# A change to a kernel

A Trainium2 kernel in Tile. Each change is traced through the code before it is run; then its result is given, and at the end why.

## The inputs

From the reference program:

~~~python
D_MODEL = 1024
BATCH = 1
SEQ = 512
DEPTH = 2
GRID_W = 64
N_MEM = 256
HEAD_DIM = 64
N_BRANCH = 4
BRANCH_WIDTH = D_MODEL // N_BRANCH
IN_WIDTH = 9 * BRANCH_WIDTH
RET_HEADS = BRANCH_WIDTH // HEAD_DIM
RET_CHUNK = 128
ROPE_THETA = 10000.0
POOL_WINDOWS = (2, 4, 8, 16)
POOL_GROUPS = len(POOL_WINDOWS)
POOL_GROUP_DIM = BRANCH_WIDTH // POOL_GROUPS
NA_HEADS = BRANCH_WIDTH // HEAD_DIM
NA_WIN_ROWS = 8
NA_WIN_COLS = 16
NA_QBLOCK_COLS = 16
NA_KBLOCK_COLS = 2 * NA_QBLOCK_COLS
MEM_HEADS = BRANCH_WIDTH // HEAD_DIM
FF_HIDDEN = -(-8 * D_MODEL // (3 * 256)) * 256
NEG_INF = -1e30
EPS = 1e-6
MEM_LEN = 256
NORM_EPS = 1e-6
BLOCK = 128
SWA_HEADS = 8
SWA_KV_HEADS = 2
SWA_WINDOW = 128
MLA_HEADS = 8
MLA_Q_RANK = 384
MLA_KV_RANK = 256
MLA_NOPE_DIM = 64
MLA_ROPE_DIM = 32
MLA_V_DIM = 64
A_Q = SWA_HEADS * HEAD_DIM
A_KV = SWA_KV_HEADS * HEAD_DIM
EVEN_IN = A_Q + 2 * A_KV + MLA_Q_RANK + MLA_KV_RANK + MLA_ROPE_DIM
DIL_HEADS = D_MODEL // HEAD_DIM
X_HEADS = 4
def setup_inputs(seed=0):
    out = dict(first_inputs(seed))
    for name, value in second_inputs(seed + 1).items():
        if name != "x":
            out[name + "_2"] = value
    return out
def setup_inputs(seed=0):
    import zlib
    import numpy as np
    out = dict(_drawn_inputs(seed))
    spreads = {}
    factors = {'norm_mem_g': 8.0,
     'ret_norm_g': 6.57,
     'pool_scale': 4.115,
     'na_q_norm_g': 8.0,
     'na_k_norm_g': 8.0,
     'na_rpb': 8.0,
     'mem_q_norm_g': 8.0,
     'mem_k_norm_g': 8.0,
     'norm_ffn_g': 2.91,
     'l0_mix_norm_2': 8.0,
     'l0_sinks_2': 64.0,
     'l0_q_norm_2': 8.0,
     'l0_kv_norm_2': 8.0,
     'l0_x_norm_2': 8.0,
     'l0_mem_norm_2': 8.0,
     'l0_ffn_norm_2': 8.0,
     'l1_mix_norm_2': 8.0,
     'l1_x_norm_2': 8.0,
     'l1_mem_norm_2': 8.0,
     'l1_ffn_norm_2': 25.116,
     'final_norm_2': 7.848}
    for name, (base, spread) in spreads.items():
        noise = np.random.default_rng([zlib.crc32(name.encode()), seed]).standard_normal(out[name].shape)
        drawn = base * np.exp(spread * noise) if base else spread * noise
        out[name] = __import__('jax').numpy.asarray(drawn.astype(out[name].dtype))
    for name, factor in factors.items():
        out[name] = (out[name] * factor).astype(out[name].dtype)
    return out
~~~

## The kernel

This version passes the check below. Parts that the changes do not touch are left out, as marked.

~~~python
from contextlib import ExitStack
import numpy as np
import concourse.bass as bass
import concourse.tile as tile
from concourse import mybir
from concourse._compat import with_exitstack
F32 = mybir.dt.float32
F32R = mybir.dt.float32r
I32 = mybir.dt.int32
AF = mybir.ActivationFunctionType
OP = mybir.AluOpType
PSUM = bass.MemoryType.PSUM
DRAM = bass.MemoryType.DRAM
D = 1024
S = 512
# ... lines 16 to 21 left out
def shape_constants():
# ... lines 23 to 29 left out
    small = ("ident", "blk2", "ones", "zero", "inv64", "sgn64", "inv32", "sgn32", "invw0", "edge0", "invw1", "edge1", "namask")
# ... lines 31 to 69 left out
    c = {k: c[k] for k in small + tuple(k for k in c if k not in small)}
# ... lines 71 to 76 left out
WIDE = ("acc", "S", "O")
# ... lines 78 to 81 left out
def weave(main, fill, rate, lead=0.0):
    due = lead
    for _ in main:
        due += rate
        while due >= 1.0:
            due -= 1.0
            next(fill, None)
def chain(*parts):
    for g in parts:
        yield from (g() if callable(g) else g)
# ... lines 92 to 95 left out
def some(gen, n):
    for _ in range(n):
        next(gen, None)
        yield
# ... lines 100 to 102 left out
def pipeline(pairs):
    prev = None
    for p, pair in enumerate(pairs):
        if p == 0 and pair.prep:
            pair.prep()
            yield
        for i in range(pair.n):
            state = pair.first(i)
            yield
            if prev:
                prev[0].second(*prev[1:])
                if prev[1] == prev[0].n - 1:
                    prev[0].done()
                yield
            prev = (pair, i, state)
            if i == 2 and p + 1 < len(pairs) and pairs[p + 1].prep:
                pairs[p + 1].prep()
    prev[0].second(*prev[1:])
    prev[0].done()
    yield
class Net:
    def __init__(self, ctx, tc, a):
# ... lines 125 to 128 left out
        self.wp = en(name="wp", bufs=3)
# ... lines 130 to 132 left out
        self.gp = en(name="gp", bufs=8)
        self.tabp = en(name="tabp", bufs=2)
        self.sm = en(name="sm", bufs=4)
        self.dr = en(name="dr", bufs=1, space=DRAM)
        self.ps = en(name="ps", bufs=2, space=PSUM)
        self.X = [self.xp.tile([128, 512], F32, name=f"x{k}") for k in range(KT)]
        self.H = [(self.xp.tile([128, 512], F32R, name=f"hh{k}"), self.xp.tile([128, 512], F32R, name=f"hl{k}"))
# ... lines 140 to 155 left out
    def psum(self, tag, shape=(128, 512), dt=F32):
        bufs = {"acc": 2, "S": 2, "T": 2, "O": 2}[tag]
        return self.ps.tile(list(shape), dt, name=f"p_{tag}", tag=tag, bufs=bufs)
    def t(self, shape=(128, 512), name="tmp"):
        return self.tmp.tile(list(shape), F32, name=name, tag="tmp")
    def at(self, shape=(128, 512), name="at"):
        return self.act.tile(list(shape), F32, name=name, tag="a")
    def small(self, w, name, dt=F32, bufs=None):
        return self.sm.tile([128, w], dt, name=name, tag=name, bufs=bufs or (1 if w > 64 else 4))
    def gains(self, *which):
        nc, a = self.nc, self.a
        start = [("norm_mix_g", 16), ("norm_mem_g", 16), ("l0_mix_norm_2", 8), ("l1_mix_norm_2", 8)]
        first = [("norm_ffn_g", 16), ("ret_norm_g", 4), ("pool_scale", 4)]
        heads = ["na_q_norm_g", "na_k_norm_g", "mem_q_norm_g", "mem_k_norm_g"]
        second = [(f"l{l}_{k}_norm_2", 8) for l in range(2) for k in ("x", "mem", "ffn")]
        second += [("final_norm_2", 8), ("l0_q_norm_2", 3), ("l0_kv_norm_2", 2)]
        for g, rows in [{0: (0, start), 1: (1, first), 2: (2, second)}[n] for n in which]:
            st = self.tmp.tile([128, 128], F32, name="gst", tag="tmp")
            r = 0
            for k, n in rows:
                src = a[k].rearrange("l d -> (l d)") if len(a[k].shape) == 2 else a[k]
                nc.sync.dma_start(out=st[r:r + n], in_=src.rearrange("(r c) -> r c", c=128))
                self.gain[k] = (g, r)
                r += n
            if g == 1:
                for k in heads:
                    nc.sync.dma_start(out=st[r:r + 2].rearrange("p (b c) -> p b c", b=2),
                                      in_=a[k].rearrange("l (o c) -> l o c", o=1).to_broadcast([2, 2, 64]))
                    self.gain[k] = (g, r)
                    r += 2
            pt = self.psum("T")
            nc.tensor.transpose(pt[:, :r], st[:r], self.ident[:r, :r])
            t = self.const.tile([128, r], F32, name=f"gain{g}")
            nc.vector.tensor_copy(t, pt[:, :r])
            for k, (gg, o) in list(self.gain.items()):
                if gg == g and isinstance(o, int):
                    self.gain[k] = (gg, t[:, o:])
    def vec(self, name, n, l=0):
        return self.gain[name][1][:, n * l:n * l + n]
    def split(self, src, scale=None, hi=None, lo=None):
        nc = self.nc
        n = src.shape[-1]
        if hi is None:
            hi = self.act.tile([128, n], F32R, name="ah", tag="a")
            lo = self.act.tile([128, n], F32R, name="al", tag="a")
        if scale is None:
            nc.scalar.copy(hi, src)
            nc.vector.tensor_tensor(out=lo, in0=src, in1=hi.bitcast(F32), op=OP.subtract)
        else:
            nc.scalar.activation(out=hi, in_=src, func=AF.Copy, scale=scale)
            nc.vector.scalar_tensor_tensor(out=lo, in0=src, scalar=scale, in1=hi.bitcast(F32),
                                           op0=OP.mult, op1=OP.subtract)
        return hi, lo
    def chunk(self, src, kt, n):
        nc = self.nc
        with self.tc.high_priority(offset=AHEAD):
            st = self.wp.tile([128, kt, n], F32, name="ws", tag="ws", bufs=2)
# ... lines 213 to 218 left out
        wh = self.wp.tile([128, kt, n], F32R, name="wh", tag="wh")
# ... lines 220 to 225 left out
        wh, wl = w
# ... lines 227 to 230 left out
    def proj(self, *args, **kw):
        run(self.proj_steps(*args, **kw))
    def proj_steps(self, hs, W, c0, ncols, evac, n=512, tags=("acc",)):
        K = len(hs)
        for g in range(0, ncols, 256):
# ... lines 236 to 238 left out
            ps = [self.psum(tags[self.group % len(tags)]) for _ in range(nt)]
            for k0 in range(0, K, 4):
                kt = min(4, K - k0)
                w = self.chunk([(W[k0 * 128:(k0 + kt) * 128, c0 + g:c0 + g + gw], 0)], kt, gw)
                for j in range(nt):
# ... lines 244 to 249 left out
                    yield
    def proj_tok(self, *args, **kw):
        run(self.proj_tok_steps(*args, **kw))
    def proj_tok_steps(self, hs, ws, n, toks, evac, tags=("acc",)):
        nc = self.nc
        K = len(hs)
        if callable(ws):
            ws = ws()
        for i, t0 in enumerate(toks):
            self.group += 1
            ps = self.psum(tags[self.group % len(tags)])
# ... lines 261 to 270 left out
            yield
    def chunks(self, W, r0, K, c0, n):
        out = []
        for k0 in range(0, K, 4):
            kt = min(4, K - k0)
            w = self.chunk([(W[r0 + k0 * 128:r0 + (k0 + kt) * 128, c0:c0 + n], 0)], kt, n)
            out.append((w[0], w[1], kt))
        return out
    def rsqrt(self, src, w, scale, out=None, fast=False):
        nc = self.nc
        v, g = nc.vector, nc.vector if fast else nc.gpsimd
        a = self.small(w, "rs_a")
        y = self.small(w, "rs_y") if out is None else out
        t = self.small(w, "rs_t")
        it = self.small(w, "rs_i", I32)
        v.tensor_scalar(out=a, in0=src, scalar1=scale, scalar2=EPS, op0=OP.mult, op1=OP.add)
# ... lines 287 to 298 left out
    def norm_stats(self, acc, dim, name, want_bc=True):
        nc = self.nc
        ps = self.psum("T")
# ... lines 302 to 305 left out
    def spread(self, r, name):
        nc = self.nc
        pb = self.psum("T")
# ... lines 309 to 311 left out
        R = self.tabp.tile([128, 512], F32, name="R_" + name, tag="R", bufs=3)
        nc.scalar.copy(R, pb)
        return R
    def prep(self, k, g, start=False):
# ... lines 316 to 318 left out
        if g is not None:
            self.split(self.X[k], g[:, k:k + 1], *self.H[k])
# ... lines 321 to 326 left out
        if g is None:
            gf = self.vec("final_norm_2", 8)
# ... lines 329 to 331 left out
    def head_stats(self, sq, nt, r):
        ss = self.small(nt, "hd_ss")
# ... lines 334 to 339 left out
    def proj_heads_steps(self, out, hs, W, c0, toks, rt=None):
        nc = self.nc
        sq = [None]
        def evac(i, ps):
            s = 1.0 if rt is None else rt[:, i:i + 1]
            if i % 2 == 0:
                out.append(self.at((128, 2, 256), name="hz"))
                sq[0] = self.t((128, 2, 256), name="hsq")
            nc.scalar.activation(out=out[-1][:, i % 2], in_=ps, func=AF.Copy, scale=s)
            nc.scalar.activation(out=sq[0][:, i % 2], in_=ps, func=AF.Square, scale=s)
            if i % 2 == 1:
                r = self.small(8, "hd_r")
# ... lines 352 to 354 left out
        yield from self.proj_tok_steps(hs, lambda: self.chunks(W, 0, 8, c0, 256), 256, toks, evac)
    def feature_major(self, tiles, c):
        pt = self.psum("T")
# ... lines 358 to 375 left out
    def stack_k(self, src, g=None, gp=False, out=None):
        nc = self.nc
        out = out or [self.stack_tile(src.shape[-1], gp) for _ in range(4)]
        for b in range(2):
            p = slice(64 * b, 64 * b + 64)
            t = out[b]
            for d in (b, 1 - b):
# ... lines 383 to 385 left out
                else:
                    nc.scalar.activation(out=o, in_=src[p], func=AF.Copy, scale=g[p])
# ... lines 388 to 401 left out
    def rope(self, ps, C, Sn, out):
        nc = self.nc
        u = self.t(name="ru")
        for b in range(0, 128, 64):
            nc.scalar.copy(u[b:b + 32], ps[b + 32:b + 64])
            nc.scalar.copy(u[b + 32:b + 64], ps[b:b + 32])
        nc.vector.tensor_tensor(out=u, in0=u, in1=Sn, op=OP.mult)
        c = self.t(name="rc")
        nc.vector.tensor_tensor(out=c, in0=ps, in1=C, op=OP.mult)
        outs = out if isinstance(out, list) else [(out, slice(0, 128), slice(0, 128))]
        for o, d, s in outs:
            nc.vector.tensor_tensor(out=o[d], in0=c[s], in1=u[s], op=OP.add)
    def softmax(self, Sp, n, scale, bias=None, sink=None):
        nc = self.nc
        P = self.pp.tile([128, 512], F32, name="P", tag="P")
        m = self.small(1, "sm_m")
        l = self.small(1, "sm_l")
        if bias is None:
            bias = self.cv["zero"].to_broadcast([128, n])
        nc.vector.tensor_tensor_reduce(out=P[:, :n], in0=Sp, in1=bias, scale=-scale,
                                       scalar=3.0e38 if sink is None else sink[1],
                                       op0=OP.add, op1=OP.min, accum_out=m)
        nc.scalar.activation(out=P[:, :n], in_=P[:, :n], func=AF.Exp, bias=m, scale=-1.0, accum_out=l)
        if sink is not None:
            e = self.small(1, "sm_e")
            nc.scalar.activation(out=e, in_=sink[0], func=AF.Exp, bias=m)
            nc.vector.tensor_tensor(out=l, in0=l, in1=e, op=OP.add)
        r = self.small(1, "sm_r")
# ... lines 430 to 432 left out
    def exps(self, Sp, n, scale, bias, st, c, sink=None):
# ... lines 434 to 436 left out
        nc.vector.tensor_tensor_reduce(out=P[:, :n], in0=Sp, in1=bias, scale=-scale,
                                       scalar=3.0e38 if sink is None else sink,
                                       op0=OP.add, op1=OP.min, accum_out=m[:, c:c + 1])
        nc.scalar.activation(out=P[:, :n], in_=P[:, :n], func=AF.Exp, bias=m[:, c:c + 1], scale=-1.0, accum_out=l[:, c:c + 1])
        return P
    def divide(self, O, st, sinks=()):
# ... lines 443 to 445 left out
        if sinks:
            e = self.small(n, "sm_es")
# ... lines 448 to 451 left out
        r = self.small(n, "sm_rs")
        nc.vector.reciprocal(r, l)
        pb = self.psum("T")
# ... lines 455 to 459 left out
        R = self.t(name="otR")
# ... lines 461 to 463 left out
    def transposes(self, blocks, both=False):
        nc = self.nc
        pt = self.psum("T")
# ... lines 467 to 476 left out
    def causal_pair(self, heads, scale, bias, done, late=False):
# ... lines 478 to 481 left out
        def first(i):
            n = 128 * (i + 1)
            if i == 0:
                st["O"] = self.psum("O")
# ... lines 486 to 488 left out
            for score, _ in st["heads"]:
                Sp = self.psum("S")
                score(Sp, i, n)
                Ps.append(self.softmax(Sp[:, :n], n, scale, bias[:, 512 - n:512]))
# ... lines 493 to 505 left out
    def attend_causal(self, heads, scale, bias, O):
        nc = self.nc
        for i in range(4):
            n = 128 * (i + 1)
            Ps = []
            for score, _ in heads:
                Sp = self.psum("S")
                score(Sp, i, n)
                Ps.append(self.softmax(Sp[:, :n], n, scale, bias[:, 512 - n:512]))
# ... lines 515 to 523 left out
    def load_x(self, x, name, l=0):
        nc = self.nc
        nc.sync.dma_start(out=self.small_cst, in_=self.a["cst"][:, :self.small_width])
        for c in range(4):
            st = self.wp.tile([128, 4, 256], F32, name="xin", tag="ws", bufs=2)
            nc.sync.dma_start(out=st, in_=x[:, 256 * c:256 * c + 256].rearrange("(t p) d -> p t d", p=128))
            if c == 0:
                self.gains(0)
            for kk in range(2):
                pt = self.psum("acc" if kk else "T")
# ... lines 534 to 536 left out
                self.prep(2 * c + kk, self.vec(name, 8, l), True)
    def mem_norm(self, mem, g):
        return self.mem_split(self.mem_rows(mem), g)
    def mem_rows(self, mem):
        nc = self.nc
        st = [self.at((128, 512), name="mem") for _ in range(4)]
        ss = self.small(4, "mem_ss")
        sm = self.small(2, "mem_sm")
# ... lines 545 to 550 left out
        for i in range(4):
            nc.scalar.activation(out=st[i], in_=st[i], func=AF.Copy, scale=r[:, i // 2:i // 2 + 1])
        return st
    def mem_split(self, st, g):
        nc = self.nc
        out = []
        for kk in range(4):
            pt = self.psum("T")
# ... lines 559 to 564 left out
            for b in range(2):
                k = 2 * kk + b
                sl = slice(256 * b, 256 * b + 256)
                self.split(pt[:, sl], g[:, k:k + 1], hi[:, sl], lo[:, sl])
                out.append((hi[:, sl], lo[:, sl]))
        return out
    def residual_steps(self, hs, W, k0, K, scale, g_next, tags=WIDE, m0=0, m1=8):
        nc = self.nc
        def evac(m, ps):
            m += m0
            if scale == 1.0:
                nc.vector.tensor_tensor(out=self.X[m], in0=ps, in1=self.X[m], op=OP.add)
            else:
                nc.vector.scalar_tensor_tensor(out=self.X[m], in0=ps, scalar=scale, in1=self.X[m], op0=OP.mult, op1=OP.add)
# ... lines 579 to 582 left out
        run(self.residual_steps(*args, **kw))
    def ffn(self, Wa, Wg, Wd, g_next, before=None):
        nc = self.nc
        _, R = self.stats()
        for f0, fn in ((0, 8), (8, 8), (16, 6)):
            hid = []
            for p0 in range(0, fn, 2):
                c = (f0 + p0) * 128
                sa = {}
                def evac_a(j, ps):
                    a = self.t(name="fa")
                    nc.vector.tensor_tensor(out=a, in0=ps, in1=R, op=OP.mult)
                    th = self.t(name="ft")
                    nc.scalar.activation(out=th, in_=a, func=AF.Tanh, scale=0.5)
                    nc.vector.scalar_tensor_tensor(out=a, in0=th, scalar=1.0, in1=a, op0=OP.add, op1=OP.mult)
                    nc.gpsimd.tensor_tensor(out=a, in0=a, in1=R, op=OP.mult)
                    sa[j] = a
                def evac_g(j, ps):
                    a = sa[j]
                    nc.vector.tensor_tensor(out=a, in0=ps, in1=a, op=OP.mult)
                    hid.append(self.split(a))
                self.proj(self.H, Wa, c, 256, evac_a, tags=WIDE)
                self.proj(self.H, Wg, c, 256, evac_g, tags=WIDE)
            if f0 == 16 and before is not None:
                before()
            self.residual(hid, Wd, f0, fn, 0.5, g_next if f0 == 16 else False)
    def hybrid(self, l, kv):
        nc, a = self.nc, self.a
        early = callable(kv)
        if not early:
            mk, mv = kv
        rt, R = self.stats()
        Win = a["w_in"][l]
        C, Sn = self.at(name="ropeC"), self.at(name="ropeS")
        o = COFF["cos1"][0]
        nc.sync.dma_start(out=C, in_=a["cst"][:, o:o + 512])
        o = COFF["sin1"][0]
        nc.sync.dma_start(out=Sn, in_=a["cst"][:, o:o + 512])
        nc.vector.tensor_tensor(out=C, in0=C, in1=R, op=OP.mult)
        nc.vector.tensor_tensor(out=Sn, in0=Sn, in1=R, op=OP.mult)
        br = [None] * 8
        rq = [self.at(name=f"rq{j}") for j in range(2)]
        rk = [self.at(name=f"rk{j}") for j in range(2)]
        self.proj(self.H, Win, 0, 256, lambda j, ps: self.rope(ps, C, Sn, rq[j]), tags=WIDE)
        if early:
            kv = kv()
            next(kv)
        self.proj(self.H, Win, 256, 256, lambda j, ps: self.rope(ps, C, Sn, rk[j]), tags=WIDE)
        if early:
            self.gains(1)
            self.head_gains()
            self.decays()
        g_ffn = self.vec("norm_ffn_g", 8, l)
        pscale = self.vec("pool_scale", 2, l)
        nag = self.hg["na"][:, l:l + 1]
        retg = self.hg["ret"][:, 2 * l:2 * l + 2]
        toks = range(0, 512, 128)
        rv = [self.at((128, 2, 256), name=f"rv{j}") for j in range(2)]
        def ev_rv(i, ps):
            nc.scalar.activation(out=rv[i // 2][:, i % 2, :], in_=ps, func=AF.Copy, scale=rt[:, i:i + 1])
        self.proj_tok(self.H, self.chunks(Win, 0, 8, 512, 256), 256, toks, ev_rv, tags=WIDE)
        if early:
            self.rel_bias()
        pooled = []
        def ev_pool(j, ps):
            z = self.ph.tile([128, 544], F32, name="plv", tag="big", bufs=4)
            nc.gpsimd.memset(z[:, 0:16], 0.0)
            nc.gpsimd.memset(z[:, 528:544], 0.0)
            nc.vector.tensor_tensor(out=z[:, 16:528], in0=ps, in1=R, op=OP.mult)
            s = z
            for w in ((2,), (2, 4, 8))[j]:
                nx = self.ph.tile([128, 544], F32, name="pls", tag="big", bufs=4)
                if w == 2:
                    nc.gpsimd.tensor_tensor(out=nx[:, 1:544], in0=s[:, 0:543], in1=s[:, 1:544], op=OP.add)
                else:
                    d = w // 4
                    nc.gpsimd.tensor_tensor(out=nx[:, w // 2:544 - w // 2], in0=s[:, w // 2 - d:544 - w // 2 - d],
                                            in1=s[:, w // 2 + d:544 - w // 2 + d], op=OP.add)
                s = nx
            d = (1, 4)[j]
            o = self.ph.tile([128, 544], F32, name="plo", tag="big", bufs=4)[:, :512]
            nc.gpsimd.tensor_copy(o[0:64], s[0:64, 16:528])
            nc.gpsimd.tensor_tensor(out=o[64:128], in0=s[64:128, 16 - d:528 - d], in1=s[64:128, 16 + d:528 + d], op=OP.add)
            e = self.cv[f"edge{j}"]
            ed = self.small(16, "pled")
            nc.vector.tensor_tensor(out=ed[:, 0:8], in0=o[:, 0:8], in1=e[:, 0:8], op=OP.mult)
            nc.vector.tensor_tensor(out=ed[:, 8:16], in0=o[:, 504:512], in1=e[:, 8:16], op=OP.mult)
            nc.vector.scalar_tensor_tensor(out=o, in0=o, scalar=self.cv[f"invw{j}"], in1=z[:, 16:528], op0=OP.mult, op1=OP.subtract)
            nc.vector.tensor_tensor(out=o[:, 0:8], in0=ed[:, 0:8], in1=z[:, 16:24], op=OP.subtract)
            nc.vector.tensor_tensor(out=o[:, 504:512], in0=ed[:, 8:16], in1=z[:, 520:528], op=OP.subtract)
            pooled.append(o)
        self.proj(self.H, Win, 1024, 256, ev_pool, tags=WIDE)
        nq = self.proj_heads(self.H, Win, 1280, toks, rt)
        if early:
            next(kv)
        nk = self.proj_heads(self.H, Win, 1536, toks, rt)
        nvd = self.dr.tile([512, 256], F32, name=f"nvd{l}", tag=f"nvd{l}")
        def ev_nv(i, ps):
            z = self.t((128, 256), name="nvz")
            nc.scalar.activation(out=z, in_=ps, func=AF.Copy, scale=rt[:, i:i + 1])
            nc.sync.dma_start(out=nvd[128 * i:128 * i + 128, :], in_=z)
        self.proj_tok(self.H, self.chunks(Win, 0, 8, 1792, 256), 256, toks, ev_nv)
        if early:
            mk, mv = finish(kv)
        nv = []
        for cb in range(4):
            cs = min(max(cb * 16 - 8, 0), 32)
            v = self.at((128, 2, 256), name="nvt")
            for ch in range(2):
                for kr in range(4):
# ... lines 693 to 706 stand in the diff
            qs = self.stack_q(rq[hp], gp=True)
            ks = self.stack_k(rk[hp], gp=True)
            O = self.psum("O")
            Gs = []
            for b in range(2):
                h = 2 * hp + b
                G = self.ph.tile([128, 896], F32, name="G", tag="big", bufs=4)
                G2 = self.small(128, "G2")
                lf = self.lg[:, 4 * l + h:4 * l + h + 1]
                nb = self.nlg[:, 8 + 4 * l + h:8 + 4 * l + h + 1]
                mid = slice(384, 512)
                nc.gpsimd.tensor_scalar(out=G[:, mid], in0=dist[:, mid], scalar1=0.0, scalar2=lf, op0=OP.max, op1=OP.mult)
                nc.gpsimd.tensor_scalar(out=G2, in0=dist[:, mid], scalar1=0.0, scalar2=nb, op0=OP.min, op1=OP.mult)
                nc.gpsimd.tensor_tensor(out=G[:, mid], in0=G[:, mid], in1=G2, op=OP.add)
                nc.scalar.activation(out=G[:, mid], in_=G[:, mid], func=AF.Exp)
# ... lines 722 to 727 stand in the diff
                for b in range(2):
                    Sp = self.psum("S")
                    kc = slice(128 * i, 128 * i + 128)
                    nc.tensor.matmul(out=Sp, lhsT=ks[b][:, kc], rhs=qs[b], start=True, stop=False)
                    nc.tensor.matmul(out=Sp, lhsT=ks[2 + b][:, kc], rhs=qs[b], start=False, stop=True)
                    P = self.pp.tile([128, 512], F32, name="RP", tag="P")
                    nc.vector.tensor_tensor(out=P, in0=Sp, in1=Gs[b][:, 384 - 128 * i:896 - 128 * i], op=OP.mult)
                    Ps.append(P)
                for b in range(2):
                    h = 2 * hp + b
                    nc.tensor.matmul(out=O[64 * b:64 * b + 64, :], lhsT=rv[i // 2][:, i % 2, 64 * h:64 * h + 64], rhs=Ps[b],
                                     start=i == 0, stop=i == 3)
            yield
            of = self.t(name="retf")
            nc.scalar.activation(out=of, in_=O, func=AF.Copy, scale=0.125)
            pt = self.psum("T")
            for i in range(4):
                nc.tensor.transpose(pt[:, 128 * i:128 * i + 128], of[:, 128 * i:128 * i + 128], self.ident)
            o = ro[hp] = self.at(name="reto")
            sq = self.t(name="hsq")
            nc.scalar.activation(out=sq, in_=pt, func=AF.Square)
            r = self.small(8, "hd_r")
            self.head_stats(sq.rearrange("p (h c) -> p h c", c=64), 8, r)
            nc.vector.tensor_tensor(out=o.rearrange("p (h c) -> p h c", c=64), in0=pt.rearrange("p (h c) -> p h c", c=64),
                                    in1=r.rearrange("p (h o) -> p h o", o=1).to_broadcast([128, 8, 64]), op=OP.mult)
        def finish_retention(hp):
            o = ro[hp].rearrange("p (i c) -> p i c", i=4)
            for j in range(2):
                nc.vector.tensor_tensor(out=o[:, 2 * j:2 * j + 2], in0=o[:, 2 * j:2 * j + 2],
                                        in1=sg[j][:, :, 128 * hp:128 * hp + 128], op=OP.mult)
            pt = self.feature_major([o[:, 0:2], o[:, 2:4]], 0)
            br[hp] = self.split(pt, retg[:, hp:hp + 1])
            yield
        perm = lambda t: t.rearrange("p (b r c) -> p r b c", b=4, r=8)
        blk = lambda t: t.rearrange("p (r b c) -> p r b c", r=8, b=4)
        def neighbourhood(hp):
            st = {}
            def prep():
                st["q"] = self.stack_q(blk(self.feature_major(nq, hp)), perm, True)
                out = [self.ph.tile([128, 896], F32R, name="nst", tag="big", bufs=4)[:, :512] for _ in range(4)] if hp == 0 else None
                st["k"] = self.stack_k(self.feature_major(nk, hp), nag, True, out)
                st["b"] = []
                for b in range(2):
                    h = 2 * hp + b
                    bt = self.ph.tile([128, 8, 48], F32, name="nab", tag="nab", bufs=2)
# ... lines 773 to 778 left out
            def first(cb):
                if cb == 0:
                    st["O"] = self.psum("O")
# ... lines 782 to 784 left out
                for b in range(2):
                    if cb != 2:
                        bm = self.ph.tile([128, 8, 32], F32, name="bm", tag="bm", bufs=4)
# ... lines 788 to 791 left out
                    Sp = self.psum("S")
# ... lines 793 to 804 left out
            def done():
# ... lines 806 to 809 left out
                br[4 + hp] = (hi, lo)
            return Pair(first, second, done, prep)
        def memory(hp):
            st = {}
            def prep():
                st["q"] = self.stack_q(self.feature_major(mq, hp), gp=True)
            def first(i):
                if i == 0:
                    st["O"] = self.psum("O")
                Ps = []
                for b in range(2):
                    Sp = self.psum("S")[:, :256]
                    self.scores(Sp, st["q"], [t[:, hp] for t in mk], b, slice(128 * i, 128 * i + 128), lambda t: t)
                    Ps.append(self.softmax(Sp, 256, 1.0))
                return Ps
            def second(i, Ps):
                pt = self.transposes([Ps[b][:, 128 * j:128 * j + 128] for j in range(2) for b in range(2)])
                for j in range(2):
                    for b in range(2):
                        h = 2 * hp + b
                        nc.tensor.matmul(out=st["O"][64 * b:64 * b + 64, 128 * i:128 * i + 128], lhsT=mv[:, j, 64 * h:64 * h + 64],
                                         rhs=pt[:, 256 * j + 128 * b:256 * j + 128 * b + 128], start=j == 0, stop=j == 1)
            def done():
                br[6 + hp] = self.split(st["O"])
            return Pair(first, second, done, prep)
        mq, sg = [], [self.at((128, 2, 256), name=f"sg{j}") for j in range(2)]
        def ev_rg(i, ps):
            z = self.t((128, 256), name="rgz")
            s = sg[i // 2][:, i % 2]
            nc.scalar.activation(out=z, in_=ps, func=AF.Copy, scale=rt[:, i:i + 1])
            nc.scalar.activation(out=s, in_=z, func=AF.Tanh, scale=0.5)
            nc.vector.scalar_tensor_tensor(out=s, in0=s, scalar=1.0, in1=z, op0=OP.add, op1=OP.mult)
        Wg, Wb = a["w_gate"][l], a["w_branch"][l]
        xd = self.dr.tile([D, 512], F32, name=f"xd{l}", tag=f"xd{l}")
        for m in range(KT):
            nc.sync.dma_start(out=xd[128 * m:128 * m + 128, :], in_=self.X[m])
        merged = []
        def branch(n, first=False, last=False, tags=WIDE):
            for m in range(0, 8, 2):
                gates = {}
                def ev_gate(j, ps):
                    z = self.t(name="gz")
                    nc.vector.tensor_tensor(out=z, in0=ps, in1=R, op=OP.mult)
                    gt = self.gp.tile([128, 512], F32, name="gate", tag="gate")
                    nc.scalar.activation(out=gt, in_=z, func=AF.Tanh, scale=0.5)
                    gates[j] = gt
                def ev_up(j, ps):
                    acc = self.X[m + j]
                    o = acc if first else gates[j]
                    nc.vector.scalar_tensor_tensor(out=o, in0=gates[j], scalar=1.0, in1=ps, op0=OP.add, op1=OP.mult)
                    if not first:
                        nc.gpsimd.tensor_tensor(out=acc, in0=acc, in1=o, op=OP.add)
                    if last:
                        merged.append(self.split(acc))
                yield from self.proj_steps(self.H, Wg, n * D + m * 128, 256, ev_gate, tags=tags)
# ... lines 865 to 876 stand in the diff
        for m in range(KT):
            nc.sync.dma_start(out=self.X[m], in_=xd[128 * m:128 * m + 128, :])
        self.residual(merged, a["w_out"][l], 0, 8, 0.5, g_ffn)
    def hybrid_kv(self, l):
        nc, a = self.nc, self.a
        st = self.mem_rows(a["mem"][0])
        yield
        mT = self.mem_split(st, self.vec("norm_mem_g", 8, l))
        mk = [self.act.tile([128, 2, 256], F32R, name="mk", tag="a") for _ in range(4)]
        mv = self.at((128, 2, 256), name="mv")
        yield
        Wm = a["w_mem_kv"][l]
        z = self.proj_heads(mT, Wm, 0, range(0, 256, 128))
        self.proj_tok(mT, self.chunks(Wm, 0, 8, 256, 256), 256, range(0, 256, 128),
                      lambda i, ps: nc.scalar.copy(mv[:, i, :], ps))
        for c in range(2):
            self.stack_k(self.feature_major(z, c), self.hg["mem"][:, l:l + 1], out=[t[:, c] for t in mk])
        yield mk, mv
    def cross_kv(self, l):
        nc, a = self.nc, self.a
        kv = {}
        def steps():
            st = self.mem_rows(a["mem_2"][0])
            yield
            mT = self.mem_split(st, self.vec(f"l{l}_mem_norm_2", 8))
            yield
            mk = kv["k"] = [self.at((128, 2, 256), name=f"xk{j}") for j in range(2)]
            mv = kv["v"] = [self.at((128, 2, 256), name=f"xv{j}") for j in range(2)]
            Wkv = a[f"l{l}_w_xkv_2"]
            yield from self.proj_steps(mT, Wkv, 0, 512, lambda j, ps: nc.scalar.copy(mk[j // 2][:, j % 2, :], ps), n=256)
            for c in range(2):
                yield from self.proj_tok_steps(mT, lambda: self.chunks(Wkv, 0, 8, 512 + 256 * c, 256), 256, range(0, 256, 128),
                                               lambda i, ps: nc.scalar.copy(mv[c][:, i, :], ps))
        return steps(), kv
    def positions(self):
        nc = self.nc
        pi = self.tmp.tile([128, 512], I32, name="posi", tag="tmp")
        nc.sync.dma_start(out=pi, in_=self.a["positions_2"].to_broadcast([128, 512]))
        pf = self.t(name="posf")
        nc.vector.tensor_copy(pf, pi)
        out = {}
        two_pi = 2.0 * np.pi
        parts = []
        rest = two_pi
        for bits in (8, 9, 9):
# ... lines 922 to 949 left out
    def scaled_trig(self, nm, R):
        nc = self.nc
        C, Sn = [self.ph.tile([128, 512], F32, name="rope", tag="rope", bufs=4) for _ in range(2)]
        nc.vector.tensor_tensor(out=C, in0=self.trig[nm][0], in1=R, op=OP.mult)
        nc.vector.tensor_tensor(out=Sn, in0=self.trig[nm][1], in1=R, op=OP.mult)
        return C, Sn
# ... lines 956 to 966 left out
    def even(self):
        nc, a = self.nc, self.a
        P = "l0_"
        g_x = self.vec("l0_x_norm_2", 8)
        g_q = self.vec("l0_q_norm_2", 3)
        g_kv = self.vec("l0_kv_norm_2", 2)
        sink = self.small(8, "sink")
        nc.sync.dma_start(out=sink, in_=a["l0_sinks_2"].rearrange("(o h) -> o h", o=1).to_broadcast([128, 8]))
        rt, R = self.stats()
        Win = a["l0_w_in_2"]
        C, Sn = self.scaled_trig("64", R)
        nsink = self.small(8, "nsink")
        nc.vector.tensor_scalar(out=nsink, in0=sink, scalar1=-1.0, scalar2=None, op0=OP.mult)
        ks = []
        vtok, vT = self.at((128, 4, 128), name="swv"), self.t(name="swvT")
        def ev_kv(j, ps):
            if j == 0:
                k2 = [self.t(name="swk") for _ in range(2)]
                self.rope(ps, C, Sn, [(k2[0], slice(0, 64), slice(0, 64)), (k2[0], slice(64, 128), slice(0, 64)),
                                      (k2[1], slice(0, 64), slice(64, 128)), (k2[1], slice(64, 128), slice(64, 128))])
                for t in k2:
                    hi, lo = self.split(t)
# ... lines 989 to 991 left out
        self.proj(self.H, Win, 512, 256, ev_kv, tags=WIDE)
        qt = [self.at(name=f"swq{j}") for j in range(4)]
        def project_q(g, tags):
            return self.proj_steps(self.H, Win, 256 * g, 256, lambda j, ps: self.rope(ps, C, Sn, qt[2 * g + j]), tags=tags)
        run(project_q(0, WIDE))
# ... lines 997 to 1001 left out
        def project_z():
            cq = [self.at(name=f"cq{j}") for j in range(5)]
            def ev_z(j, ps):
                nc.vector.tensor_tensor(out=cq[j], in0=ps, in1=R, op=OP.mult)
            yield from self.proj_steps(self.H, Win, 768, 256, ev_z, tags=WIDE)
            yield from self.proj_steps(self.H, Win, 1024, 384, lambda j, ps: ev_z(2 + j, ps))
# ... lines 1008 to 1010 left out
            yield from project_q(1, ("acc",))
            ps = self.psum("acc")
            Cm, Sm = self.scaled_trig("32", R)
            for k0 in range(0, 8, 4):
                w = self.chunk_rope([(Win[k0 * 128:k0 * 128 + 512, 1344:1440], 4)], 1)
                for k in range(4):
                    self.mm3(ps, w, k, slice(0, 128), self.H[k0 + k], k0 + k == 0, k0 + k == 7)
                yield
# ... lines 1019 to 1022 left out
            qn.extend(self.split(cq[j], g_q[:, j:j + 1], *self.H[j]) for j in range(3))
            kn.extend(self.split(cq[3 + j], g_kv[:, j:j + 1], *self.H[3 + j]) for j in range(2))
            R_lat.update(q=self.scaled_trig("32", self.spread(r_q, "cq")), kv=self.spread(r_kv, "ckv"))
            yield
        heads = [None] * 8
        def swa_pair(j):
# ... lines 1029 to 1032 left out
            def first(i):
                lo = max(0, 128 * (i - 1))
                n = 128 * (i + 1) - lo
                if i == 0:
                    st["O"] = self.psum("O")
                    st["sums"] = self.small(8, "sm_ms"), self.small(8, "sm_ls")
                Ps = []
                for b in range(2):
                    Sp = self.psum("S")
# ... lines 1042 to 1053 left out
            def done():
                o = self.divide(st["O"], st["sums"], [sink[:, h:h + 1] for h in (2 * j, 2 * j + 1)])
                heads[j] = self.split(o, None, *(self.H[3 + j] if j >= 2 else (None, None)))
# ... lines 1057 to 1060 left out
        def mla_proj(hq):
# ... lines 1062 to 1068 left out
            ps = self.psum("acc")
# ... lines 1070 to 1077 left out
            yield
            vv = self.at((128, 4, 128), name="mlav")
            ps = self.psum("acc")
# ... lines 1081 to 1084 left out
            yield
            w = self.chunk_rope([(Wuq[:, 192 * hq:192 * hq + 192], 3)], 2)
            hs = []
            for b in range(2):
                ps = self.psum("acc")
                for k in range(3):
                    self.mm3(ps, w, k, slice(128 * b, 128 * b + 128), qn[k], k == 0, k == 2)
                q = self.at(name="mlaq")
# ... lines 1093 to 1099 left out
                if b == 0:
                    pt = self.psum("T")
# ... lines 1102 to 1106 left out
                yield
        def mla_pair(hq):
            def done(O):
                heads[4 + hq] = self.split(O)
            return self.causal_pair(lambda: mla.pop(hq), MLA_SCALE, causal, done, late=True)
        fill = project_z()
        run(some(fill, 4))
        pt = self.psum("T")
# ... lines 1115 to 1117 left out
        fill = chain(fill, xkv, lambda: mla_proj(0))
        weave(pipeline([swa_pair(j) for j in range(4)]), fill, 1.0, 1.0)
        run(fill)
        half = self.residual_steps(heads[:4], a["l0_w_out_2"], 0, 4, 1.0, False, tags=("acc",))
        fill = chain(*[g for hq in range(1, 4) for g in ((lambda hq: lambda: mla_proj(hq))(hq), some(half, 1))], half)
        weave(pipeline([mla_pair(hq) for hq in range(4)]), fill, 0.7)
        run(fill)
# ... lines 1125 to 1129 left out
        with self.tc.high_priority(offset=AHEAD):
# ... lines 1131 to 1137 left out
    def odd(self):
        nc, a = self.nc, self.a
        g_x = self.vec("l1_x_norm_2", 8)
        rt, R = self.stats()
        C, Sn = self.scaled_trig("64", R)
        W = a["l1_w_qkv_2"]
        dil = self.cst("dil", self.ph, tag="causal")
        heads = []
        def project(g, tags):
            q = [self.at(name="dq") for _ in range(2)]
            k = [self.at(name="dk") for _ in range(2)]
            v = [self.at((128, 2, 256), name="dv") for _ in range(2)]
            self.proj(self.H, W, 256 * g, 256, lambda j, ps: self.rope(ps, C, Sn, q[j]), tags=tags)
            self.proj(self.H, W, D + 256 * g, 256, lambda j, ps: self.rope(ps, C, Sn, k[j]), tags=tags)
            def ev(i, ps):
                nc.scalar.activation(out=v[i // 2][:, i % 2, :], in_=ps, func=AF.Copy, scale=rt[:, i:i + 1])
            self.proj_tok(self.H, self.chunks(W, 0, 8, 2 * D + 256 * g, 256), 256, range(0, 512, 128), ev, tags)
            return q, k, v
        nxt = project(0, WIDE)
        for g in range(4):
# ... lines 1158 to 1160 left out
            for hp in range(2):
                O = self.psum("O")
# ... lines 1163 to 1167 left out
                heads.append(self.split(O))
# ... lines 1169 to 1176 left out
    def cross(self, l, kv, g_next):
# ... lines 1178 to 1180 left out
        _, R = self.stats()
        heads = [None] * 4
        q = [self.at(name="xq") for _ in range(4)]
        def pair(h):
            st = {}
            c, b = h // 2, h % 2
            def first(i):
                if i == 0:
                    st["O"] = self.psum("O")
                Ps = []
                for t in range(2 * i, 2 * i + 2):
                    Sp = self.psum("S")[:, :256]
# ... lines 1193 to 1200 left out
            def done():
                heads[h] = self.split(st["O"])
            return Pair(first, second, done, n=2)
        def project(c, tags):
            return self.proj_steps(self.H, a[p + "w_xq_2"], 256 * c, 256,
                                   lambda j, ps: nc.vector.tensor_tensor(out=q[2 * c + j], in0=ps, in1=R, op=OP.mult), tags=tags)
        Wo = a[p + "w_xo_2"]
        run(project(0, WIDE))
        fill = project(1, ("acc",))
        weave(pipeline([pair(0), pair(1)]), fill, 0.5)
        run(fill)
        fill = self.residual_steps(heads[:2], Wo, 0, 2, 1.0, False, ("acc",), 0, 4)
        weave(pipeline([pair(2), pair(3)]), fill, 0.5)
        run(fill)
        self.residual(heads[2:], Wo, 2, 2, 1.0, g_next, WIDE, 0, 4)
        self.residual(heads, Wo, 0, 4, 1.0, g_next, WIDE, 4, 8)
    def rel_bias(self):
        nc = self.nc
        rp = self.small(96, "rpb_p")
        nc.vector.memset(rp, 0.0)
        nc.sync.dma_start(out=rp[:120, 32:63], in_=self.a["na_rpb"].rearrange("l h a b -> (l h a) b"))
        self.rpd = self.dr.tile([16, 120 * 48], F32, name="rpd")
        for c in range(16):
            nc.sync.dma_start(out=self.rpd[c:c + 1, :].rearrange("o (a b) -> (o a) b", b=48), in_=rp[:120, 31 - c:79 - c])
    def head_gains(self):
        nc = self.nc
        self.hg = {}
        for nm, n, w, sc in (("na", "na_q_norm_g", 2, 0.125), ("mem", "mem_q_norm_g", 2, 0.125), ("ret", "ret_norm_g", 4, 0.5)):
            t = self.const.tile([128, w], F32, name="hg_" + nm)
            nc.vector.tensor_scalar(out=t, in0=self.gain[n][1][:, :w], scalar1=sc, scalar2=None, op0=OP.mult)
            if nm != "ret":
                nc.vector.tensor_tensor(out=t, in0=t, in1=self.gain[nm + "_k_norm_g"][1][:, :w], op=OP.mult)
            self.hg[nm] = t
    def decays(self):
        nc = self.nc
        v = nc.vector
        d = self.small(16, "dec", bufs=1)
        for i, nm in enumerate(("ret_decay_fwd", "ret_decay_bwd")):
            nc.sync.dma_start(out=d[:, 8 * i:8 * i + 8],
                              in_=self.a[nm].rearrange("l h -> (l h)").rearrange("(o h) -> o h", o=1).to_broadcast([128, 8]))
        e = self.small(16, "dec_e", bufs=1)
        z = self.small(16, "dec_z", bufs=1)
        z2 = self.small(16, "dec_z2", bufs=1)
        s = self.small(16, "dec_s", bufs=1)
        nc.scalar.activation(out=e, in_=d, func=AF.Abs)
        nc.scalar.activation(out=e, in_=e, func=AF.Exp, scale=-1.0)
        v.tensor_scalar(out=z, in0=e, scalar1=2.0, scalar2=None, op0=OP.add)
        v.reciprocal(z, z)
        v.tensor_tensor(out=z, in0=z, in1=e, op=OP.mult)
        v.tensor_tensor(out=z2, in0=z, in1=z, op=OP.mult)
        v.memset(s, 1.0 / 17)
        for n in (15, 13, 11, 9, 7, 5, 3, 1):
            v.tensor_tensor(out=s, in0=s, in1=z2, op=OP.mult)
            v.tensor_scalar(out=s, in0=s, scalar1=1.0 / n, scalar2=None, op0=OP.add)
        v.tensor_tensor(out=s, in0=s, in1=z, op=OP.mult)
        v.tensor_scalar(out=z, in0=d, scalar1=0.0, scalar2=None, op0=OP.min)
        self.lg = self.const.tile([128, 16], F32, name="lg")
        self.nlg = self.const.tile([128, 16], F32, name="nlg")
        v.scalar_tensor_tensor(out=self.lg, in0=s, scalar=-2.0, in1=z, op0=OP.mult, op1=OP.add)
        v.tensor_scalar(out=self.nlg, in0=self.lg, scalar1=-1.0, scalar2=None, op0=OP.mult)
    def output(self, out):
        nc = self.nc
        r, _ = self.stats(False)
        for i in range(4):
            for c in range(2):
                pt = self.psum(("T", "acc", "S", "O")[(2 * i + c) % 4])
                for k in range(4):
                    nc.tensor.transpose(pt[:, 128 * k:128 * k + 128], self.X[4 * c + k][:, 128 * i:128 * i + 128], self.ident)
                o = self.at(name="out")
                if c:
                    nc.scalar.activation(out=o, in_=pt, func=AF.Copy, scale=r[:, i:i + 1])
# ... lines 1272 to 1275 left out
def tile_net(ctx: ExitStack, tc: tile.TileContext, a: dict, out: bass.AP, stages=("h0", "h1", "even", "odd")):
# ... lines 1277 to 1279 left out
    if stages[0] not in ("h0", "h1"):
        net.gains(1, 2)
    kv = None
    for n, s in enumerate(stages):
        follows = stages[n + 1] if n + 1 < len(stages) else None
        g_next = net.vec(*mix[follows]) if follows else None
        if s in ("h0", "h1"):
# ... lines 1287 to 1290 left out
            if follows is None or s == "h1":
                net.gains(2)
            if s == "h1":
                net.ph = ctx.enter_context(tc.tile_pool(name="ph2", bufs=1))
# ... lines 1295 to 1303 left out
        else:
            l = 0 if s == "even" else 1
            if not hasattr(net, "trig"):
                net.ph = ctx.enter_context(tc.tile_pool(name="ph2", bufs=1))
                net.positions()
            ckv = (net.even if l == 0 else net.odd)()
            net.cross(l, ckv, net.vec(f"l{l}_ffn_norm_2", 8))
# ... lines 1311 to 1325 left out
~~~

## The check

Each version is built for the chip and then run in the instruction-level simulator with its race detector on. The run must end, and the outputs must be finite and agree with the reference within bounds. A version can fail by a data race, a semaphore race, a deadlock, NaN or inf, wrong values, a read of memory that it has not written, or a refusal by the build. The simulator fills memory that was never written with NaN and refuses most reads of bytes that still belong to an earlier tile. Tile gives a tile its slot at its first write; tiles of one tag take their slots in the order in which the code first writes them, while other ready work may be reordered; a deadlock over slots is found when the kernel is built.

## Change 1, to the kernel above

~~~diff
--- before.py
+++ after.py
@@ -693,14 +693,6 @@
                     r = 4 * ch + kr
                     nc.sync.dma_start(out=v[32 * kr:32 * kr + 32, ch, :], in_=nvd[64 * r + cs:64 * r + cs + 32, :])
             nv.append(v)
-        for j in range(2):
-            wg = self.small(128, "plw")
-            nc.gpsimd.memset(wg, 0.0)
-            for b in range(2):
-                nc.sync.dma_start(out=wg[64 * b:64 * b + 64, 64 * b:64 * b + 64], in_=a["pool_w"][l][2 * j + b])
-            po = self.psum("T")
-            nc.tensor.matmul(out=po, lhsT=wg, rhs=pooled[j], start=True, stop=True)
-            br[2 + j] = self.split(po, pscale[:, j:j + 1])
         dist = self.cst("dist", self.ph, tag="big", bufs=4)
         ro = [None, None]
         def retention(hp):
@@ -722,6 +714,7 @@
                 nc.scalar.activation(out=G[:, 0:384], in_=dist[:, 0:384], func=AF.Exp, scale=nb)
                 nc.scalar.activation(out=G[:, 512:896], in_=dist[:, 512:896], func=AF.Exp, scale=lf)
                 Gs.append(G)
+            yield
             for i in range(4):
                 yield
                 Ps = []
@@ -865,12 +858,20 @@
                 yield from self.proj_steps([br[2 * n], br[2 * n + 1]], Wb[n], m * 128, 256, ev_up, tags=tags)
         fill = chain(self.proj_heads_steps(mq, self.H, Win, 2048, toks, rt),
                      self.proj_tok_steps(self.H, lambda: self.chunks(Win, 0, 8, 768, 256), 256, toks, ev_rg))
-        weave(chain(retention(0), retention(1)), fill, 0.8)
+        weave(chain(retention(0), retention(1)), fill, 0.67)
         run(fill)
+        for j in range(2):
+            wg = self.small(128, "plw")
+            nc.gpsimd.memset(wg, 0.0)
+            for b in range(2):
+                nc.sync.dma_start(out=wg[64 * b:64 * b + 64, 64 * b:64 * b + 64], in_=a["pool_w"][l][2 * j + b])
+            po = self.psum("T")
+            nc.tensor.matmul(out=po, lhsT=wg, rhs=pooled[j], start=True, stop=True)
+            br[2 + j] = self.split(po, pscale[:, j:j + 1])
         fill = branch(1, first=True, tags=("acc",))
-        weave(pipeline([neighbourhood(0), neighbourhood(1)]), fill, 0.75, 3.0)
+        weave(pipeline([neighbourhood(0), neighbourhood(1)]), fill, 1.25, 2.0)
         fill = chain(some(fill, 6), lambda: finish_retention(0), fill, lambda: finish_retention(1), branch(0, tags=("acc",)))
-        weave(pipeline([memory(0), memory(1)]), fill, 0.75, 3.0)
+        weave(pipeline([memory(0), memory(1)]), fill, 1.0, 3.0)
         run(fill)
         run(branch(2))
         run(branch(3, last=True))
~~~

### Trace

1. The hunks, in order.
 - Hunk 1 removes the pool block: two `wg` tiles (tag "plw"), two `po` banks (PSUM tag "T"), the reads of `pooled[j]`, and four `split` tiles of tag "a".
 - Hunk 2 adds a bare `yield` in `retention` after the `Gs` loop.
 - Hunk 3 changes the retention rate from 0.8 to 0.67, reinserts the pool block after `run(fill)`, and changes the neighbourhood weave to 1.25/2.0 and the memory weave to 1.0/3.0.

2. Who writes what the moved block reads? `pooled` is filled by `ev_pool` inside `self.proj(self.H, Win, 1024, 256, ev_pool, tags=WIDE)`, which comes earlier. `pscale`, `a["pool_w"]` and `l` are in scope. `wg` is memset before the DMAs land in it. The matmul operands are the same SBUF tiles, with one [128, 512] fp32 bank as output. Names and operands are sound.

3. Who reads `br[2]` and `br[3]`? Only `branch(1)`, through `[br[2 * n], br[2 * n + 1]]`. That generator is created after the moved block and first advanced in the neighbourhood weave, so the entries are no longer `None` by then.

4. How long does `pooled[j]` live? It is `self.ph.tile([128, 544], F32, name="plo", tag="big", bufs=4)[:, :512]`, so it occupies one of four "big" slots. Its last reader is the matmul with `rhs=pooled[j]`. Before the change that matmul preceded `dist`; now it follows both retentions in the code.

5. "big" first writes up to the end of the retentions, in code order: `plv`, `pls`, `plo` for j=0; `plv`, three `pls`, `plo` for j=1; then `dist`, then G(b=0) and G(b=1) of `retention(0)`, then two more for `retention(1)`. During j=1, `plo` of j=0 holds one slot. `plv` takes a second until the subtractions, and the `pls` tiles turn over in the remaining two. That part can proceed, since each `pls` is released as the next steps consume it.

6. After j=1 the two `plo` tiles hold two slots. `dist = self.cst("dist", self.ph, tag="big", bufs=4)` takes the third. It is read again by `retention(1)` (`in0=dist[:, mid]`, `in_=dist[:, 0:384]`), so it stays. G(b=0) takes the fourth; it is read by `in1=Gs[b][:, 384 - 128 * i:896 - 128 * i]` for i=0..3. G(b=1) is first written by the gpsimd `tensor_scalar` into `G[:, mid]` and needs a fifth slot. Live set: 2 + 1 + 1 + 1 = 5 against `bufs=4`.

7. Can one of the four be freed without G(b=1)?
 - G(b=0): its release needs all four of its product multiplies. For i=0 the `Sp` and `P` of b=1 come between, and that `P` reads G(b=1). Tags "S" and "P" are first written in code order, so the i=1 b=0 product stands behind the stalled b=1 product. It cannot be released.
 - `dist`: it waits for `retention(1)`, whose G tiles come after G(b=1) in the same tag. It cannot be released.
 - `pooled[0]` or `pooled[1]`: either would be freed by the pool matmul, which depends by data only on `wg` and `pooled`. Could the scheduler hoist it?

8. The hoist tested: the matmul's output is `po = self.psum("T")`, and tag "T" has 2 buffers. Ahead of it in the code stands `pt = self.psum("T")` in `retention(0)`, written by transposes of `of`, which reads `O`. `O` needs the matmuls on `Ps[b]` for b=1, hence G(b=1). First writes of tag "T" keep code order, so `po` cannot be written before that `pt`. Chain: G(b=1) waits for `pooled`, `pooled` waits for `po`, `po` waits for the retention `pt`, `pt` waits for `O`, and `O` waits for G(b=1). The cycle is closed.

9. Does the previous code have the same shortage? There `pooled` was consumed first: `dist` + 2 G = 3, a fourth G fits, and the last takes G(b=0)'s slot after `retention(0)`. It fits four.

10. Remaining hunks. Yields per retention go from 5 to 6, so fill due is 10 × 0.8 = 8 before and 12 × 0.67 = 8.04 now, and `run(fill)` drains any rest. The new neighbourhood and memory rates only change the interleave; `finish_retention(0)` still precedes `branch(0)` in the chain, and `next(fill, None)` tolerates exhaustion. Nothing earlier than step 8 arises here.

11. Weighing: the slot cycle in "big" and "T" lies on every schedule that keeps tag order, and it arises in the first hybrid layer. The build's slot allocation should find it before any simulation. Bufs and tags are all printed; the body of `cst` is not, but its call passes `tag="big", bufs=4`. The forecast is a deadlock.

Verdict before the run: it deadlocks (chance of passing: 4 in 100).

### Result

The version deadlocked.

~~~text
DeadlockException: Deadlock detected!
Tile plw_2021 (needed by I-2022, InstMemset from kernel.py::865) is waiting for a slot of tag 'plw' (without tag= or offset=, a tile's tag is its name) of pool 'sm' (bufs=1); all of that tag's slots are held by plw_2011.
Tile nab_2348 (needed by I-2349, InstDMACopy from kernel.py::768) is waiting for a slot of tag 'nab' (without tag= or offset=, a tile's tag is its name) of pool 'ph0' (bufs=2); all of that tag's slots are held by nab_2059, nab_2068.
Tile bm_2366 (needed by I-2367, InstTensorTensor from kernel.py::782) is waiting for a slot of tag 'bm' (without tag= or offset=, a tile's tag is its name) of pool 'ph0' (bufs=4); all of that tag's slots are held by bm_2132, bm_2145, bm_2174, bm_2187.
Tile stack_1774 (needed by I-1778, InstTensorCopy from kernel.py::385) is waiting for a slot of tag 'gate' of pool 'gp' (bufs=8); all of that tag's slots are held by stack_1485, stack_1488, stack_1491, stack_1492, stack_1493, stack_1494, stack_1768, stack_1771.
Tile G_1512 (needed by I-1514, InstTensorScalarPtr from kernel.py::710) is waiting for a slot of tag 'big' of pool 'ph0' (bufs=4); all of that tag's slots are held by G_1504, c_dist_1472, plo_710, plo_741.
Tile G2_1788 (needed by I-1790, InstTensorScalarPtr from kernel.py::711) is waiting for a slot of tag 'G2' (without tag= or offset=, a tile's tag is its name) of pool 'sm' (bufs=1); all of that tag's slots are held by G2_1513.
Tile p_S_1627 (needed by I-1628, InstMatmult from kernel.py::724) is waiting for a slot of tag 'S' of pool 'ps' (bufs=2); all of that tag's slots are held by p_S_1566, p_S_1622.
Tile ws_2235 (needed by I-2236, InstDMACopy from kernel.py::215) is waiting for a slot of tag 'ws' (without tag= or offset=, a tile's tag is its name) of pool 'wp' (bufs=2); all of that tag's slots are held by ws_2109, ws_2202.
[cut]
~~~

## Trying a fix

Steps 6 to 8 found it: `G_1512` finds tag 'big' (bufs=4) held by `G_1504`, `c_dist_1472`, `plo_710` and `plo_741`. The repair must give the waiting `plo` tiles slots elsewhere; tag "a" loses the four early splits, so it has room.

~~~diff
--- before.py
+++ after.py
@@ -661,5 +661,5 @@
                 s = nx
             d = (1, 4)[j]
-            o = self.ph.tile([128, 544], F32, name="plo", tag="big", bufs=4)[:, :512]
+            o = self.at(name="plo")
             nc.gpsimd.tensor_copy(o[0:64], s[0:64, 16:528])
             nc.gpsimd.tensor_tensor(out=o[64:128], in0=s[64:128, 16 - d:528 - d], in1=s[64:128, 16 + d:528 + d], op=OP.add)
~~~

In "big", `dist` and two `G` now need three of four slots. In "a", retention holds two `plo` tiles instead of four splits: a recount gives 23 live at most, and the passing kernel already holds about 23 when the neighbourhood starts. The memory splits reach about 22. Risks are unprinted users of "a" and the new weave rates, which place the second neighbourhood's stacks between two gates; that pair should still drain. Space totals stay unchanged. Chance of passing: 85 in 100.

The patched version passed the check.

The run confirms that the build finds a slot order and that the check passes; the patched version was not run on a chip. The patch cures the fault and keeps every line of the change, at the price of two "a" slots from the pooling to the pool matmuls. The try's word "must" is too strong: moving the `plo` tiles out of "big" is one way to make room, and a larger `bufs` for "big" was not tried. "So it has room", the counts 23 and 22, and the placing of stacks between two gates rest partly on left-out lines, and the pass gives none of these numbers. The new weave rates were not tested alone.

## Why change 1 failed

The deciding rule, that tiles of one tag are first written in code order, is stated with the check; the slot count comes from the code and the message. A tile keeps its slot until its last reader has run. Where a reader that was moved back cannot be issued earlier, the tiles of the tag first written in between must make do, in turn, with the remaining slots.

Before the change the pool matmuls stood ahead of `dist`, so no retention tile lay between the `plo` tiles and their last reader. The hold through "T" follows from that rule; the printed message does not show that wait.

On a chip. The build stops while the instructions are being ordered, so no program exists and nothing reaches a chip.

The trace in hindsight. Steps 6 to 8 decided it: the slot count, then the closure through "P" and "T", and these steps hold. Step 11's "Bufs and tags are all printed" says too much: the slot counts of tags "P" and "a" are set in lines left out, but the deadlock forecast counts neither. In step 9 the "fourth G" is the fourth tile, which is the third G.

The recount in step 10 holds: 10 × 0.8 = 8 and 12 × 0.67 = 8.04.

The result settles the `cst` doubt of step 11, since `dist` is listed as a holder of "big". Step 8's hold on `po` through "T" rests on the ordering rule. The patched version keeps the late pool block and the new rates, so its pass shows that neither needs to be undone once the `plo` tiles leave "big". The trace named no second fault, and no run showed one.

To carry over. When a consumer is moved behind code that allocates from the same tag, add the extended tiles to that code's simultaneously live tiles and compare with `bufs`. Then check whether the consumer's own output tag lets it be issued before that code finishes.
